# A change to a kernel

A Trainium2 kernel in raw Bass. Each change is traced through the code before it is run; then its result is given, and at the end why.

## The inputs

From the reference program:

~~~python
D_MODEL = 1024
BATCH = 1
SEQ = 512
DEPTH = 1
MEM_LEN = 256
ROPE_THETA = 500000.0
EPS = 1e-6
NEG = -1e30
Q_BLOCK = 128
N_BRANCH = 3
BRANCH_WIDTH = 512
A_HEADS = 8
A_HEAD_DIM = 64
A_ROT = A_HEAD_DIM // 4
IDX_HEADS = 8
IDX_DIM = 64
IDX_ROT = IDX_DIM // 4
TOPK_MAX = 256
B_HEADS = 8
B_NOPE = 64
B_ROPE = 32
B_VDIM = 64
B_QK = B_NOPE + B_ROPE
B_Q_RANK = 384
B_KV_RANK = 256
M_HEADS = 4
M_HEAD_DIM = 128
SPLITS = (
    A_HEADS * A_HEAD_DIM,
    A_HEADS * A_HEAD_DIM,
    A_HEADS * A_HEAD_DIM,
    IDX_HEADS * IDX_DIM,
    IDX_DIM,
    IDX_HEADS,
    BRANCH_WIDTH,
    B_Q_RANK,
    B_KV_RANK,
    B_ROPE,
    BRANCH_WIDTH,
    M_HEADS * M_HEAD_DIM,
    BRANCH_WIDTH,
    N_BRANCH * D_MODEL,
)
D_IN = (4 * A_HEADS * A_HEAD_DIM + IDX_DIM + IDX_HEADS + BRANCH_WIDTH
        + B_Q_RANK + B_KV_RANK + B_ROPE + BRANCH_WIDTH
        + M_HEADS * M_HEAD_DIM + BRANCH_WIDTH + N_BRANCH * D_MODEL)
POOL_WINDOWS = (2, 4, 8, 16)
N_HEADS = 16
def setup_inputs(seed=0):
    out = dict(first_inputs(seed))
    for name, value in second_inputs(seed + 1).items():
        if name != "x":
            out[name + "_2"] = value
    return out
def setup_inputs(seed=0):
    import zlib
    import numpy as np
    out = dict(_drawn_inputs(seed))
    spreads = {}
    factors = {'g_norm': 8.0,
     'g_qn_a': 8.0,
     'g_kn_a': 8.0,
     'g_cq': 8.0,
     'g_ckv': 8.0,
     'g_qn_b': 8.0,
     'g_kn_b': 8.0,
     'g_mem': 8.0,
     'g_qn_m': 8.0,
     'g_kn_m': 8.0,
     'pe_k_2': 64.0,
     'pe_v_2': 30.28,
     'norm_mix_2': 8.0,
     'w_in_2': 5.917,
     'w_pool_2': 6.052,
     'pool_scale_2': 8.0,
     'w_ck1_2': 8.0,
     'w_ck2_2': 8.0,
     'w_cv1_2': 8.0,
     'w_cv2_2': 8.0,
     'w_proj_pool_2': 6.054,
     'w_proj_nsa_2': 8.0,
     'w_out_2': 5.795,
     'norm_mlp_2': 64.0,
     'w_ff1_2': 8.0,
     'w_ff2_2': 8.0}
    for name, (base, spread) in spreads.items():
        noise = np.random.default_rng([zlib.crc32(name.encode()), seed]).standard_normal(out[name].shape)
        drawn = base * np.exp(spread * noise) if base else spread * noise
        out[name] = __import__('jax').numpy.asarray(drawn.astype(out[name].dtype))
    for name, factor in factors.items():
        out[name] = (out[name] * factor).astype(out[name].dtype)
    return out
~~~

## The kernel

This version passes the check below. Parts that the changes do not touch are left out, as marked.

~~~python
from contextlib import ExitStack
import itertools
import numpy as np
import concourse.bass as bass
from concourse import mybir
ALU = mybir.AluOpType
ACT = mybir.ActivationFunctionType
AX = mybir.AxisListType
F32 = mybir.dt.float32
F32R = mybir.dt.float32r
I32 = mybir.dt.int32
P = 128
S = 512
TT = S // P
D = 1024
# ... lines 16 to 19 left out
EPS = 1e-6
# ... lines 21 to 115 left out
    step = count(2) - count(1)
# ... lines 117 to 154 left out
def two_block_kernel(
# ... lines 156 to 159 left out
    with ExitStack() as ctx:
# ... lines 161 to 289 left out
        stat = place("stat", [P, 64])
# ... lines 291 to 318 left out
        names = (
# ... lines 320 to 323 left out
            "squares", "sq_made", "cq_squares", "b_squares", "mean_made", "root_made", "gate_half", "x_added", "x_turned", "xt_hi", "xt_lo", "r1_spread", "first_half_hi", "gate1_tanh", "r_spread", "r_turned", "r_kept", "gate_tanh", "tile_done", "stat_of", "pow_of", "stat_ready", "pow_done", "dve_step", "sin_in", "sin_out", "half_set",
# ... lines 325 to 333 left out
        sem = {n: ctx.enter_context(nc.semaphore(n)) for n in names}
# ... lines 335 to 588 left out
                        sp.wait_ge(sem["x_added"], 8)
# ... lines 590 to 635 left out
        def _(pool):
# ... lines 637 to 641 left out
            def inv_sqrt(n):
                pool.wait_ge(sem["stat_ready"], pows[0] + 1)
                pool.tensor_tensor(rstd[:, 0:n], stat[:, 0:n], half[:, 0:n], ALU.pow).then_inc(sem["pow_done"], 1)
# ... lines 645 to 686 left out
            def inv_sqrt_rows(c, first, n):
                pool.wait_ge(sem["stat_ready"], pows[0] + 1)
                pool.tensor_tensor(rstd_x[:, c:c + n], stat[:, first:first + n], half[:, 0:n], ALU.pow)\
# ... lines 690 to 755 left out
            for t in range(TT):
                pool.wait_ge(sem["stat_of"], t + 1)
                pool.tensor_tensor(rstd[:, t:t + 1], stat[:, t:t + 1], half[:, 0:1], ALU.pow).then_inc(sem["pow_of"], 1)
# ... lines 759 to 857 left out
                    pe.wait_ge(sem["x_added"], 8 * (r - 1) + 4 * (k // 4) + 4)
# ... lines 859 to 1485 left out
        def _(act):
# ... lines 1487 to 1511 left out
            def row_squares(t, src, c, before):
                wait(act, sem["squares"], before)
                act.activation(junk[:, D:2 * D], src, ACT.Square, accum_out=stat[:, c:c + 1]).then_inc(sem["squares"], 1)
# ... lines 1515 to 1674 left out
            roots(0, stat, 64)
# ... lines 1676 to 1809 left out
            roots(2, stat, 32)
# ... lines 1811 to 1817 left out
            for h in range(4):
                head_gain(0, h, "q")
                head_gain(0, h, "k")
                if h == 0:
                    roots(3, stat, 32)
# ... lines 1823 to 1889 left out
            def squares(n, b, scratch):
                act.wait_ge(sem["squares"], 3 + 8 * n + 4 * b)
                for k, t in enumerate(OUT_TILES if n < 2 else range(TT)):
                    act.wait_ge(sem["x_added"], 8 * n + 4 * b + k + 1)
                    act.activation(scratch(t), proj[:, t, XRES + S * b:XRES + S * b + S], ACT.Square,
                                   accum_out=stat[:, 4 * b + t:4 * b + t + 1]).then_inc(sem["squares"], 1)
# ... lines 1896 to 1899 left out
            def raw_hi(n, v, p_out, p_next, width, scratch):
                for q in (8, 9, 12):
                    next_hi(p_out + q, S)
                squares(n, 0, scratch)
# ... lines 1904 to 1909 left out
                squares(n, 1, scratch)
# ... lines 1911 to 2078 left out
            squares(2, 0, relu_tile)
# ... lines 2080 to 2088 left out
            act.wait_ge(sem["squares"], 3 + 16 + 4)
            for t in range(TT):
                for k in range(2):
                    act.wait_ge(sem["x_added"], 20 + 2 * t + k + 1)
                    c = XRES + S + 256 * k
                    act.activation(proj[:, t, D + 256 * k:D + 256 * k + 256], proj[:, t, c:c + 256], ACT.Square,
                                   accum_out=stat[:, 4 + 4 * k + t:5 + 4 * k + t]).then_inc(sem["squares"], 1)
# ... lines 2096 to 2099 left out
        def _(dve):
            steps = [0]
            def step(ins):
                steps[0] += 1
                ins.then_inc(sem["dve_step"], 1)
                dve.wait_ge(sem["dve_step"], steps[0])
# ... lines 2106 to 2113 left out
            def head_sums(sq, c, n, dst):
                nt = sq.shape[1]
                step(dve.tensor_reduce(dst[:, c:c + nt * n].rearrange("p (t h) -> p t h", t=nt),
                                       sq.rearrange("p t (h d) -> p t h d", h=n), AX.X, ALU.add))
# ... lines 2118 to 2121 left out
            def mean_of(src, c, n, width):
                return dve.tensor_scalar(src[:, c:c + n], src[:, c:c + n], 1.0 / width, EPS, ALU.mult, ALU.add)
            def over_rms(k, src, n):
# ... lines 2125 to 2129 left out
                step(dve.tensor_scalar(z, z, -0.5, 1.5, ALU.mult, ALU.add))
                step(dve.tensor_tensor(r, r, z, ALU.mult))
            def rotate_gained(a, b, g, t):
# ... lines 2133 to 2137 left out
                step(dve.tensor_tensor(b, t[2], t[3], ALU.add))
# ... lines 2139 to 2142 left out
            def mean(c, n, width):
                mean_of(stat, c, n, width).then_inc(sem["stat_ready"], 1)
                powers[0] += 1
            def rotate(a, b, cos, sin, t1, t2):
# ... lines 2147 to 2151 left out
                return dve.tensor_tensor(b, t2[0], t2[1], ALU.add)
# ... lines 2153 to 2168 left out
            for t in (0, 2):
                step(dve.tensor_tensor_reduce(junk[:, 0:D], proj[:, t, XRES:XRES + D], proj[:, t, XRES:XRES + D],
                                              1.0, 0.0, ALU.mult, ALU.add, stat[:, 4 + t:5 + t]))
            for k in range(4, 8):
                turned_lo(0, k, VEC["norm"])
            dve.wait_ge(sem["squares"], 2)
# ... lines 2175 to 2180 left out
            step(dve.tensor_scalar(ang[:, 2], ang[:, 0], 1.0 / TWO_PI, ROUND, ALU.mult, ALU.add))
# ... lines 2182 to 2185 left out
            for c, src in ((c1, 0), (c2, 3), (c3, 3)):
                step(dve.scalar_tensor_tensor(ang[:, 3], ang[:, 2], -float(c), ang[:, src], ALU.mult, ALU.add))
            dve.tensor_scalar(ang[:, 1], ang[:, 3], PI_LOW, -PI_LOW, ALU.min, ALU.max).then_inc(sem["sin_in"], 1)
            dve.wait_ge(sem["mem_in"], 16)
            step(dve.tensor_tensor_reduce(junk[:, 0:D], proj[:, 0, 2792:2792 + D], proj[:, 0, 2792:2792 + D],
                                          1.0, 0.0, ALU.mult, ALU.add, stat[:, 0:1]))
            dve.wait_ge(sem["squares"], 3)
# ... lines 2193 to 2195 left out
            step(dve.tensor_scalar(cos1[:], cos1[:], -2.0, 1.0, ALU.mult, ALU.add))
# ... lines 2197 to 2245 left out
            for n, (i, h) in enumerate((i, h) for i in range(1, TT) for h in range(HEADS)):
# ... lines 2247 to 2250 left out
                dve.scalar_tensor_tensor(index[i], sc[:, n % 4, 0:w], wi8[:, i, h:h + 1],
                                         causal_mask(i) if h == 0 else index[i], ALU.mult, ALU.add)\
# ... lines 2253 to 2258 left out
            for i in range(1, TT):
                step(dve.tensor_scalar(index[i], index[i], 0.5 * TAKEN, NEG, ALU.is_gt, ALU.mult))
                step(dve.tensor_tensor(index[i], index[i], causal_mask(i), ALU.add))
            def silu(n):
                z = proj[:, :, (ZA, ZB, ZM)[n]:(ZA, ZB, ZM)[n] + S]
                dve.wait_ge(sem["z_tanh"], n + 1)
                dve.scalar_tensor_tensor(z, z_tanh[n][:], 1.0, z, ALU.add, ALU.mult)\
                   .then_inc(sem["z_ready"], 1)
            dve.wait_ge(sem["sq_made"], 2)
            head_sums(sq_a[:], 0, 16, stat)
            mean_of(stat, 0, 64, 64).then_inc(sem["mean_made"], 1)
# ... lines 2270 to 2275 left out
            step(dve.tensor_reduce(kr_sq[:], s_, AX.X, ALU.add))
            step(dve.tensor_tensor(kr, kr, rows["kb"][0][:].unsqueeze(1).to_broadcast([P, TT, 32]), ALU.mult))
            step(rotate_heads(KR, 1, 32, 0, 16, cosb, sinb, rot_scratch(64)))
            over_rms(0, stat, 64)
# ... lines 2280 to 2302 left out
            def mask_step(stage, pos):
                p, sc_of = entry(stage, pos), sc_slots(stage)
                places = score_places(stage, pos)
                for u, (b, c) in zip((2 * p, 2 * p + 1), places):
# ... lines 2307 to 2309 left out
                    dve.tensor_tensor_reduce(sc_of[u % SC][:, 0:w["n"]], bank[b][:, c:c + w["n"]], w["mask"],
                                             -w["scale"], BIG, ALU.add, ALU.min, negmax[:, u % SC:u % SC + 1])\
# ... lines 2312 to 2397 left out
            def take_compressed(g, quad, banks):
                mask = col["cmask"].rearrange("p (t n) -> p t n", t=TT).unsqueeze(2).to_broadcast([P, TT, 4, 32])
                dve.wait_ge(sem["cmp_turned"], 2 * g + quad + 1)
                dve.tensor_tensor(sc_c[:, :, 4 * quad:4 * quad + 4],
                                  bank[banks[quad]][:].rearrange("p (t h n) -> p t h n", t=TT, h=4),
                                  mask, ALU.add).then_inc(sem["cmp_taken"], 1)
# ... lines 2404 to 2412 left out
            def sum_compressed(n):
                z, c = of_quad(n), csum[:, :, of_quad(n)]
                dve.wait_ge(sem["cmp_exp"], n + 1)
                step(dve.tensor_reduce(c, sc_c[:, :, z], AX.X, ALU.add))
# ... lines 2417 to 2445 left out
            for r in range(2):
                dve.wait_ge(sem["b_squares"], 2 * r + 1)
                head_sums(sq_q[:], 0, 4, stat)
                dve.wait_ge(sem["b_squares"], 2 * r + 2)
                head_sums(sq_k[:], 16, 4, stat)
                k_stat = stat[:, 16:32].rearrange("p (t h) -> p t h", t=TT)
                step(dve.tensor_tensor(k_stat, k_stat, kr_sq[:].unsqueeze(2).to_broadcast([P, TT, 4]), ALU.add))
                mean_of(stat, 0, 32, 96).then_inc(sem["mean_made"], 1)
                over_rms(2 + r, stat, 32)
# ... lines 2455 to 2470 left out
            def weigh(strip, first, gated, merged, tiles=(2, 3, 0, 1), final=False):
# ... lines 2472 to 2482 left out
                for m in tiles:
                    g = mix2[:, 4 * b + m, :] if gated is None else cols(gated, 4 * b + m)
                    o = (g if merged is None else cols(merged, 4 * b + m)) if first else g
                    ins = dve.scalar_tensor_tensor(o, g, 1.0, banks[m][:], ALU.add, ALU.mult)
# ... lines 2487 to 2491 left out
                if not first:
                    for m in range(4):
                        o = mix2[:, 4 * b + m, :] if merged is None else cols(merged, 4 * b + m)
                        ins = dve.tensor_tensor(o, o, cols(gated, 4 * b + m), ALU.add)
# ... lines 2496 to 2507 left out
            def add_strip(i, s, half_of):
                banks = strip_wait(i, s)
                for t in range(TT):
                    v = proj[:, t, XRES + S * half_of:XRES + S * half_of + S]
                    ins = dve.tensor_tensor(v, v, banks[t][:], ALU.add)
                ins.then_inc(sem["emptied_d"], 1)
            def residual(n, s, b):
                banks = strip_wait(0, lambda j: s + b)
                for t in range(TT):
                    v = proj[:, t, XRES + S * b:XRES + S * b + S]
                    dve.tensor_tensor(v, v, banks[t][:], ALU.add).then_inc(sem["x_added"], 1)
                dve.wait_ge(sem["x_added"], 8 * n + 4 * b + 4)
                dve.sem_inc(sem["emptied_d"], 1)
            def sum_rows(n, part):
# ... lines 2522 to 2532 left out
                dve.tensor_tensor(s1, a21, a22, ALU.add).then_inc(sem["row_sums"], 1)
# ... lines 2534 to 2543 left out
            def add_out(n, s, m):
# ... lines 2545 to 2547 left out
                for r, c in OUT_ADDS[m]:
                    for u in range(2):
                        v = proj[:, 2 * r + u, XRES + S * c:XRES + S * c + S]
                        ins = dve.tensor_tensor(v, v, bank[OUT_BANK[m] + u][:], ALU.add)
# ... lines 2552 to 2554 left out
                    dve.sem_inc(sem["x_added"], 2)
                if m in (2, 3):
                    dve.sem_inc(sem["emptied_d"], 1)
            def add_and_turn(n, s, v):
# ... lines 2559 to 2566 left out
                dve.wait_ge(sem["squares"], 3 + 8 * n + 8)
                step(dve.tensor_tensor(stat[:, 0:4], stat[:, 0:4], stat[:, 4:8], ALU.add))
                dve.tensor_scalar(stat[:, 0:4], stat[:, 0:4], 1.0 / D, EPS, ALU.mult, ALU.add)\
# ... lines 2570 to 2616 left out
            for k, (name, pe_col) in enumerate((("ck", VEC["pek"]), ("cv", VEC["pev"]))):
                b = group_wait(name, 0)
                dve.memset(flat[k][:, :, 2 * NCMP:64], 0.0)
                for par in range(2):
                    for g in range(2):
# ... lines 2622 to 2624 left out
                        for k2 in range(2):
                            c = pe_col + 8 * k2
                            ins = dve.tensor_tensor(flat[k][r, 8 * k2:8 * k2 + 8, NCMP * g:NCMP * g + NCMP], lo[k2],
                                                    vec[r, c:c + 8].unsqueeze(2).to_broadcast([64, 8, NCMP]), ALU.add)
# ... lines 2629 to 2638 left out
            step(dve.tensor_scalar(gsig[:], gsig[:], 1.0, 0.5, ALU.add, ALU.mult))
# ... lines 2640 to 2649 left out
            step(dve.tensor_scalar(s_, s_, 0.044715, 1.0, ALU.mult, ALU.add))
            dve.tensor_tensor(s_, s_, h, ALU.mult).then_inc(sem["tanh_in"], 1)
            dve.wait_ge(sem["tanh_out"], 2)
            dve.scalar_tensor_tensor(hid[:, 2, :], s_, 1.0, h, ALU.add, ALU.mult).then_inc(sem["hid_in"], 1)
# ... lines 2654 to 2739 left out
            def add_product(i, t, m, banks):
                dve.wait_ge(sem["product_done"], at(i, lambda j: 7 * t(j) + PRODUCTS.index(m) + 1))
                for u in range(2):
# ... lines 2743 to 2745 left out
                    if o is not None:
                        ins = dve.tensor_tensor(o, o, bank[banks + u][:], ALU.add)
                    elif isinstance(i, int):
                        ins = dve.tensor_copy(part_sums[z][:, u, :], bank[banks + u][:])
                    else:
                        ins = dve.tensor_tensor(part_sums[z][:, u, :], part_sums[z][:, u, :], bank[banks + u][:], ALU.add)
# ... lines 2752 to 2760 left out
                dve.tensor_tensor(b12, b22, b12, ALU.subtract).then_inc(sem["t_made"], 1)
                dve.tensor_tensor(t2, b22, t1, ALU.subtract).then_inc(sem["t_made"], 1)
                dve.wait_ge(sem["quarter_in2"], at(i, lambda j: 16 * t(j) + 16))
                dve.wait_ge(sem["t_made"], at(i, lambda j: 4 * t(j) + 3))
                dve.tensor_tensor(t4, b21, t2, ALU.subtract).then_inc(sem["t_made"], 1)
            def row_sums(i, t):
                dve.wait_ge(sem["emptied_d"], at(i, lambda j: strips_emptied("D", STRIP_FF + t(j))))
                dve.tensor_tensor(h_sums[:, 2], a11, a21, ALU.subtract)
                step_(i, t, 0, dve.tensor_tensor(h_sums[:, 0], a21, a22, ALU.add))
                step_(i, t, 1, dve.tensor_tensor(h_sums[:, 1], h_sums[:, 0], a11, ALU.subtract))
                dve.tensor_tensor(h_sums[:, 3], a12, h_sums[:, 1], ALU.subtract).then_inc(sem["h_summed"], 1)
            def weights_lo(i, t):
                for m in ITEMS_D:
                    dve.wait_ge(sem["item_hi"], at(i, lambda j: 7 * t(j) + ITEMS.index(m) + 1))
                    dve.tensor_tensor(item_lo[m][:], quarter[item_of[m]][:], item_hi[m][:].bitcast(F32), ALU.subtract)\
                       .then_inc(sem["item_lo"], 1)
            def ff_step(i, parity, t):
                two, one, three = 4 * parity, 4 * parity + 2, 4 - 4 * parity
                if not isinstance(i, int):
                    add_product(i, lambda j: t(j) - 1, 3, 4 * parity)
                row_sums(i, t)
                if not isinstance(i, int):
                    weight_sums(i, t)
                rows_lo(i, t)
                weights_lo(i, t)
                hidden(i, lambda j: t(j) + 1)
                add_product(i, t, 6, two)
                square(i, lambda j: t(j) + 1)
                add_product(i, t, 1, one)
                add_product(i, t, 7, two)
                add_product(i, t, 5, three)
                add_product(i, t, 4, two)
                add_product(i, t, 2, one)
            def step_(i, t, n, ins):
                ins.then_inc(sem["half_sums"], 1)
                dve.wait_ge(sem["half_sums"], at(i, lambda j: 2 * t(j) + n + 1))
            weight_sums(0, lambda j: 0)
            dve.wait_ge(sem["r_kept"], 1)
            dve.tensor_tensor(r_squared[:], r_rows[:], r_rows[:], ALU.mult).then_inc(sem["r_squared"], 1)
            dve.wait_ge(sem["r_squared"], 1)
            hidden(0, lambda j: 0)
            square(0, lambda j: 0)
            ff_step(0, 0, lambda j: 0)
            with dve.Fori(1, 4) as i:
                ff_step(i, 1, lambda j: 2 * j - 1)
                ff_step(i, 0, lambda j: 2 * j)
            for k, half_ in enumerate((slice(0, 2), slice(2, 4))):
                dve.wait_ge(sem["h_hi"], 22 + k)
                dve.tensor_tensor(h_last[1][:, half_], h_raw[:, half_], h_last[0][:, half_].bitcast(F32), ALU.subtract)\
                   .then_inc(sem["h_lo"], 1)
            add_product(7, lambda j: 6, 3, 4)
            dve.wait_ge(sem["fin_in"], 16)
            step(dve.tensor_scalar(gfin[:], gfin[:], D ** 0.5, None, ALU.mult))
            dve.wait_ge(sem["product_added"], 49)
            upper, lower = proj[:, 0:2, XRES:XRES + D], proj[:, 2:4, XRES:XRES + D]
            for v, z in ((upper[:, :, S:D], 0), (lower[:, :, 0:S], 0), (lower[:, :, S:D], 0)):
                ins = dve.tensor_tensor(v, v, part_sums[z][:], ALU.add)
            ins.then_inc(sem["sums_joined"], 1)
            dve.wait_ge(sem["sums_joined"], 1)
            for v, z in ((upper[:, :, S:D], 1), (lower[:, :, S:D], 2)):
                ins = dve.tensor_tensor(v, v, part_sums[z][:], ALU.add)
            ins.then_inc(sem["sums_joined"], 1)
            dve.wait_ge(sem["sums_joined"], 2)
            residual(2, STRIP_LAST, 0)
            def gain_first(t):
                dve.tensor_tensor(proj[:, t, 0:S], proj[:, t, XRES:XRES + S], gfin[:, 0:S], ALU.mult)\
                   .then_inc(sem["first_gained"], 1)
            def first_half(t, gained):
                dve.wait_ge(sem["first_gained"], gained)
                dve.wait_ge(sem["pow_of"], t + 1)
                dve.tensor_scalar(proj[:, t, 0:S], proj[:, t, 0:S], rstd[:, t:t + 1], None, ALU.mult)\
                   .then_inc(sem["x_out"], 1)
            for t in range(TT):
                dve.wait_ge(sem["tile_done"], t + 1)
                for k in range(2):
                    v = proj[:, t, XRES + S + 256 * k:XRES + S + 256 * k + 256]
                    dve.tensor_tensor(v, v, bank[4 * ((STRIP_LAST + 1) % 2) + t][:, 256 * k:256 * k + 256], ALU.add)\
                       .then_inc(sem["x_added"], 1)
                if 0 < t < TT - 1:
                    gain_first(2 * (t - 1))
# ... lines 2841 to 2853 stand in the diff
                    gain_first(1)
            first_half(TT - 1, 4)
_INS = ["x", "mem", "positions", "g_norm", "w_in", "g_qn_a", "g_kn_a", "g_cq", "g_ckv", "w_uq", "w_ukv", "g_qn_b",
        "g_kn_b", "g_mem", "w_mem_kv", "g_qn_m", "g_kn_m", "w_branch", "w_out", "norm_mix_2", "w_in_2", "w_pool_2",
        "pool_scale_2", "pe_k_2", "pe_v_2", "w_ck1_2", "w_ck2_2", "w_cv1_2", "w_cv2_2", "w_proj_pool_2",
        "w_proj_nsa_2", "w_out_2", "norm_mlp_2", "w_ff1_2", "w_ff2_2", "norm_final_2"]
def kernel(**inputs):
    import concourse.bacc as bacc
    from concourse.bass_utils import run_bass_kernel_spmd
    nc = bacc.Bacc("TRN2", target_bir_lowering=False, num_devices=1)
    arrays, args = {}, {}
    for name in _INS:
        a = np.ascontiguousarray(inputs[name])
        arrays[f"in_{name}"] = a
        args[name] = nc.dram_tensor(f"in_{name}", a.shape, mybir.dt.from_np(a.dtype), kind="ExternalInput").ap()
    out = nc.dram_tensor("out_0", (1, S, D), F32, kind="ExternalOutput").ap()
    two_block_kernel(nc, out=out, **args)
    r = run_bass_kernel_spmd(nc, [arrays], core_ids=[0])
    return r.results[0]["out_0"]
~~~

## The check

Each version is built for the chip and then run in the instruction-level simulator with its race detector on. The run must end, and the outputs must be finite and agree with the reference within bounds. A version can fail by a data race, a semaphore race, a deadlock, NaN or inf, wrong values, a read of memory that it has not written, or a refusal by the build. The simulator fills memory that was never written with NaN and refuses most reads of bytes that still belong to an earlier tile. The race detector takes semaphore waits and drains, with what follows from them, as order. Queue order serves between TensorE's matmuls and transposes, except in the row-tile case below; on another engine it does not order a compute instruction's write after an earlier compute instruction's read, whatever the distance. It also counts as data races, when nothing orders them, two engines on one PSUM bank and 32-partition quadrant, reads included; two matmuls from different row tiles of one tiling mode into one bank and quadrant; and two Pool instructions in which different Q7 cores both read or both write the same 16 partitions, the cores being counted from each operand's start partition. A wait on an engine's compute instruction covers its earlier compute instructions. Most reads of SBUF or PSUM bytes last written under another tensor's name are refused, padding included.

## Change 1, to the kernel above

~~~diff
--- before.py
+++ after.py
@@ -2841,13 +2841,13 @@
                 dve.wait_ge(sem["x_added"], 20 + 2 * t + 2)
                 dve.tensor_tensor(proj[:, t, S:2 * S], proj[:, t, XRES + S:XRES + 2 * S], gfin[:, S:2 * S], ALU.mult)\
                    .then_inc(sem["y_gained"], 1)
+                dve.wait_ge(sem["squares"], 23)
+                step(dve.tensor_scalar(stat[:, t:t + 1], stat[:, t:t + 1], D * EPS, None, ALU.add))
+                dve.wait_ge(sem["squares"], 23 + 2 * t + 2)
+                dve.tensor_scalar(stat[:, t:t + 1], stat[:, t:t + 1], stat[:, 4 + t:5 + t], stat[:, 8 + t:9 + t], ALU.add, ALU.add)\
+                   .then_inc(sem["stat_of"], 1)
                 if t == TT - 1:
                     first_half(TT - 2, 4)
-                dve.wait_ge(sem["squares"], 23 + 2 * t + 1)
-                step(dve.tensor_scalar(stat[:, t:t + 1], stat[:, t:t + 1], stat[:, 4 + t:5 + t], D * EPS, ALU.add, ALU.add))
-                dve.wait_ge(sem["squares"], 23 + 2 * t + 2)
-                dve.tensor_tensor(stat[:, t:t + 1], stat[:, t:t + 1], stat[:, 8 + t:9 + t], ALU.add)\
-                   .then_inc(sem["stat_of"], 1)
                 if t == 0:
                     gain_first(TT - 1)
                 if t == 1:
~~~

### Trace

1. The diff is one hunk, inside `for t in range(TT)` on DVE.
   - Added: `wait_ge(sem["squares"], 23)`, then a stepped `tensor_scalar` that adds `D * EPS` to `stat[:, t]` in place.
   - Kept in place: the wait for `23 + 2 * t + 2`. After it, a `tensor_scalar` replaces the `tensor_tensor`, with pointer scalars `stat[:, 4 + t]` and `stat[:, 8 + t]`, and increments `stat_of`.
   - Removed: the wait for `23 + 2 * t + 1` and the old two-add form.
   - Moved: `first_half(TT - 2, 4)` at t=3 now follows the `stat_of` increment. No allocation or PSUM bank changes.

2. Does `squares` = 23 cover `stat[:, t]`? The first part leaves 3. `squares(n, b)` starts at `3 + 8 * n + 4 * b`, so n=0 and 1 reach 19 and `squares(2, 0, relu_tile)` reaches 23. With n=2 its order is `range(TT)`, with `accum_out=stat[:, 4 * b + t:4 * b + t + 1]` at b=0, so columns 0..3 are all written by count 23. ACT itself waits for 23 before starting the quarter sums. Count 23 is the last of those four writes, and every printed increment of this semaphore is on ACT. The new wait covers every t.

3. Can ACT still write while DVE does the early add? It writes `stat[:, 4 + 4 * k + t]`: columns 4..7 for k=0 and 8..11 for k=1. DVE writes column t, 0..3. These are distinct 4-byte columns, so there is no overlap.

4. Is the combined add ready? ACT takes count to 24 and 25 at t=0, 28 and 29 at t=2, 30 and 31 at t=3. DVE waits for 25, 29 and 31 respectively, after both k sums. That one wait covers columns 4+t and 8+t, so dropping 23+2t+1 removes no needed order; column t was covered by 23.

5. Are the two DVE instructions on `stat[:, t]` ordered? Both read and write the same column. The Trainium skill page on VectorE says the DRAIN does not make a same-engine read-after-write safe, so a semaphore is needed. The first is wrapped in `step`, which increments `dve_step` and executes `dve.wait_ge(sem["dve_step"], steps[0])`. This also orders the second write after the first's read. Closed.

6. Operand legality: the first form has one immediate and `None`, as in the printed `gfin` scaling. The second has two `[P, 1]` scalars. The Trainium skill page on DVE scalar operands requires two pointer scalars to share a dtype; both are slices of the same `stat` tensor. All start at partition 0 in SBUF, so no cross-quadrant pair arises. `ALU.add, ALU.add` yields (stat[t] + stat[4+t]) + stat[8+t].

7. Values: old sum is first half + quarter + D*EPS + quarter. New sum has the same four terms, with D*EPS = 0.001024 first. Each t adds epsilon once, to its own column. Only fp32 rounding order differs. Pool reads after `stat_of` t+1, which now follows the final add just as before.

8. Does waiting introduce a cycle? DVE increments `x_added` to 20+2t+2 before these waits, and ACT needs 20+2t+1 and 20+2t+2. For t=0 that is 21 and 22; for t=3, 27 and 28. The wait for 23 is weaker than the removed wait for 24, so it cannot block anew.

9. Moved `first_half(2, 4)`: `first_gained` increments come from tile 3 (t=0), tiles 0 and 1 (t=1), tile 2 (t=2), giving 4 before t=3. It also waits `pow_of` 3, produced from `stat_of` 3 at t=2. Both are reachable.

10. Does the later position expose memory? Pool may now handle t=3 concurrently, reading `stat[:, 3]` and writing `rstd[:, 3]`. The moved instruction reads `rstd[:, 2]` and updates `proj[:, 2, 0:S]`. The following `first_half(3, 4)` updates tile 3 after `pow_of` 4. These are disjoint columns and tiles.

11. Could `x_out` counting change? On DVE, tile 2 still increments before tile 3. The `step` at t=3 used to put tile 2's completion before `stat_of` 4; that relation is gone. The consumers of `x_out`, and any increment elsewhere, are in left-out lines. No printed line relies on the old relation, so this stays a residual doubt.

12. The riskiest new access is the in-place combined add reading the early result and both quarter sums. `step` closes the former and `23 + 2 * t + 2` closes the latter. No printed line yields a fault; the forecast is that the check passes, with the unseen `x_out` waits as the remaining risk.

Verdict before the run: it passes the check (chance of passing: 88 in 100).

### Result

The version passed the check.

## Why change 1 passed

A near version failed with a data race:

~~~text
RaceCondition: Single-core race (core 0)
READ(stat_160) without proper synchronization with prior op WRITE(stat_160) which is Activation instruction #944, but this READ is only synchronized with Activation instructions through #943.
Prior Instruction I-11383 : ACT Activation wait:S[x_added]>=17 out=[dt.float32@proj_49_set+1024:[[19360, 128], [1, 512]], dt.float32@stat_160_set:[[64, 128], [1, 1]]] in=[dt.float32@proj_49_set+3816:[[19360, 128], [1, 512]], 0, 1, 0] func=ActivationFunctionType.Square  update:S[squares]++1
[cut]
~~~

From that version to this one:

~~~diff
--- before.py
+++ after.py
@@ -2842,4 +2842,5 @@
                 dve.tensor_tensor(proj[:, t, S:2 * S], proj[:, t, XRES + S:XRES + 2 * S], gfin[:, S:2 * S], ALU.mult)\
                    .then_inc(sem["y_gained"], 1)
+                dve.wait_ge(sem["squares"], 23)
                 step(dve.tensor_scalar(stat[:, t:t + 1], stat[:, t:t + 1], D * EPS, None, ALU.add))
                 dve.wait_ge(sem["squares"], 23 + 2 * t + 2)
~~~

The early add reads `stat[:, t:t + 1]` before the kept wait for `23 + 2 * t + 2`, so it needs its own order after ACT's sum. That column is the `accum_out` of `squares(2, 0, relu_tile)`. Those four increments carry `squares` from 19 to 23, in tile order, so `dve.wait_ge(sem["squares"], 23)` covers every tile.

The near version lacks only that line. Its message names an ACT Square with `S[x_added]>=17`, which is `8 * 2 + 0 + 0 + 1`: tile 0 of `squares(2, 0, ...)`, whose increment makes the count 20. DVE was ordered only through ACT #943, one short of #944. The reader is likely the added `tensor_scalar` at t = 0, since the message does not name it.

The second add is kept right by `step`, whose `dve_step` wait orders the in-place reuse, and by the kept wait for 25, 27, 29, 31, which covers both quarter columns. ACT's quarter sums go to columns 4 to 11, so they do not meet the early write to columns 0 to 3.

The deciding rule, that a read on one engine needs a wait reaching the other engine's write, comes from the check and the message. The behaviour of the near version on a chip is not run.

The trace in hindsight. The forecast was right. Step 2 decided it: counts 3, 19 and 23 recount correctly, and the near version's message confirms that this wait was needed. Step 5 closes the same-engine reuse, steps 3 and 4 the quarter sums, and step 9 the four `first_gained` increments (tile 3, then 0 and 1, then 2). Step 11 left a doubt about `x_out` on left-out lines; the pass settles it for the check, and says nothing about a chip.

To carry over. When part of a sum is moved ahead of the wait that used to cover all its inputs, recount the semaphore value at which the input still read there is complete, and check that a wait for it precedes the moved instruction.
